# A change to a kernel

A Trainium2 kernel in Tile. Each change is traced through the code before it is run; then its result is given, and at the end why.

## The inputs

From the reference program:

~~~python
D_MODEL = 1024
BATCH = 1
SEQ = 256
DEPTH = 2
D_MIX = D_MODEL
HG_HEADS = 4
HG_DK = 128
HG_DV = 128
HG_W = HG_HEADS * HG_DV
HG_CHUNK = 64
NSA_HEADS = 8
NSA_KV_HEADS = 2
NSA_DH = 64
NSA_G = NSA_HEADS // NSA_KV_HEADS
NSA_W = NSA_HEADS * NSA_DH
KV_W = NSA_KV_HEADS * NSA_DH
CMP_BLOCK = 32
CMP_STRIDE = 16
CMP_HIDDEN = 128
SLC_BLOCK = 64
SLC_TOPK = 16
SLC_Q_BLOCK = 64
WINDOW = 512
Q_BLOCK = 128
FORCE_SCORE = 1e4
ROPE_THETA = 500000.0
ROPE_DIM = NSA_DH // 4
PLE_DIM = 256
RMS_EPS = 1e-6
IN_SPLITS = (HG_W,) * 5 + (NSA_W,) + (KV_W,) * 6 + (3 * NSA_HEADS, NSA_W)
IN_COLS = 5 * HG_W + NSA_W + 6 * KV_W + 3 * NSA_HEADS + NSA_W
N_EVEN = (DEPTH + 1) // 2
N_ODD = DEPTH // 2
LRU_WIDTH = D_MODEL // 2
LRU_HEADS = 8
LRU_HEAD_DIM = LRU_WIDTH // LRU_HEADS
LRU_CONV = 4
LRU_C = 8.0
LRU_MIN_RAD = 0.9
LRU_MAX_RAD = 0.999
SC_WIDTH = D_MODEL // 2
SC_CONV = 3
EVEN_IN = 2 * LRU_WIDTH + 3 * SC_WIDTH
SGU_WIDTH = D_MODEL // 2
SGU_HEADS = 8
CHUNK = 128
FOX_HEADS = 8
def setup_inputs(seed=0):
    out = dict(first_inputs(seed))
    for name, value in second_inputs(seed + 1).items():
        if name != "x":
            out[name + "_2"] = value
    return out
def setup_inputs(seed=0):
    import zlib
    import numpy as np
    out = dict(_drawn_inputs(seed))
    spreads = {}
    factors = {'hgrn_onorm_g': 4.602,
     'nsa_qnorm_g': 8.0,
     'nsa_knorm_g': 8.0,
     'cmp_pe': 4.902,
     'ple_norm_g': 5.378,
     'lru_ba_2': 8.0,
     'lru_bx_2': 5.257,
     'sgu_norm_2': 5.59,
     'fox_bf_2': 4.945,
     'sgu_b_2': 2.892}
    for name, (base, spread) in spreads.items():
        noise = np.random.default_rng([zlib.crc32(name.encode()), seed]).standard_normal(out[name].shape)
        drawn = base * np.exp(spread * noise) if base else spread * noise
        out[name] = __import__('jax').numpy.asarray(drawn.astype(out[name].dtype))
    for name, factor in factors.items():
        out[name] = (out[name] * factor).astype(out[name].dtype)
    return out
~~~

## The kernel

This version passes the check below. Parts that the changes do not touch are left out, as marked.

~~~python
import math
from contextlib import ExitStack
import numpy as np
import concourse.bass as bass
import concourse.tile as tile
from concourse import mybir
from concourse._compat import with_exitstack
F32 = mybir.dt.float32
F32R = mybir.dt.float32r
BF = mybir.dt.bfloat16
U8 = mybir.dt.uint8
AF = mybir.ActivationFunctionType
OP = mybir.AluOpType
AX = mybir.AxisListType.X
P = 128
T = 256
D = 1024
DEPTH = 2
DFF = 2816
NB = DFF // P
NCB = 15
NC = 16
EPS = 1e-6
NEG = -1e30
TINY = 1e-37
RAW, WB = 3, 5
PAIRS = [4 * g + j for j in range(4) for g in range(2)]
IN_GROUPS = [
# ... lines 29 to 35 left out
    ("hq3", [(384, 128)]),
    ("hi", [(1024, 512)]),
    ("hz", [(2048, 512)]),
    ("hgo", [(1536, 512)]),
] + [(f"nz{j}", [(3864 + n * 64, 64) for n in PAIRS[2 * j:2 * j + 2]]) for j in range(4)]
def _pack(w, groups):
    out, offs, at = [], {}, 0
    nk = w.shape[0] // P
    for name, pieces in groups:
        cols = np.concatenate([np.arange(a, a + n) for a, n in pieces])
        out.append(w[:, cols].reshape(nk, P, len(cols)).transpose(1, 0, 2).reshape(P, -1))
        offs[name] = (at, nk, len(cols))
        at += nk * len(cols)
    return np.concatenate(out, axis=1), offs
def _blocks(n, w=P, base=0):
    return [(f"{base}_{j}", [(base + j * w, w)]) for j in range(n)]
ODD_GROUPS = [("f", [(2560, 8)])] + [(f"q{j}", [(1024 + j * P, P)]) for j in range(4)] + \
    [(f"k{j}", [(1536 + j * P, P)]) for j in range(4)] + \
    [("v", [(2048, 512)]), ("g", [(512, 512)])] + [(f"u{j}", [(j * P, P)]) for j in range(4)]
EVEN_GROUPS = [(f"{n}{j}", [(b * 512 + j * P, P)]) for b, n in ((0, "xa"), (1, "ga")) for j in range(4)] + \
    [(f"{n}{j}", [(b * 512 + j * P, P)]) for j in range(4) for b, n in ((2, "cp"), (4, "vb"), (3, "bp"))]
UP_GROUPS = [(f"{n}{b}", [(o + b * P, P)]) for b in range(NB) for n, o in (("g", 0), ("v", DFF))]
DOWN_GROUPS = [("a", [(0, 512)]), ("b", [(512, 512)])]
def _consts():
    f = np.float32
    c = {}
    c["ident"] = np.eye(P, dtype=f)
    m = np.zeros((P, 9, P), f)
    for t in range(P):
        m[: t + 1, 0, t] = 1
        m[t + 1:, 8, t] = 1
        for lv in range(7):
# ... lines 68 to 71 left out
            else:
                m[t + 1:mid, 1 + lv, t] = 1
    c["lev"] = m.reshape(P, -1)
    lm = np.zeros((P, 7, 2, 64), f)
    for lv in range(7):
        w = 64 >> lv
        up = [t for t in range(P) if t % (2 * w) >= w]
        for n, t in enumerate(up):
            s0 = t // (2 * w) * 2 * w
            lm[s0:s0 + w, lv, :, n] = 1
    c["lmask"] = lm.reshape(P, -1)
    u = np.zeros((P, T), f)
    for s in range(P):
        u[s, s:] = 1
    c["cum"] = u
    c["causal"] = np.where(np.arange(P)[None, :] <= np.arange(P)[:, None], 0.0, NEG).astype(f)
    sel = np.zeros((P, 2, 64), f)
    for s in range(P):
        sel[s, s % 2, s // 2] = 1
    c["sel"] = sel.reshape(P, -1)
    inv = np.power(f(500000.0), -np.arange(0, 16, 2, dtype=f) / f(16)).astype(f)
    ang = (np.arange(T, dtype=f)[:, None] * inv[None, :]).astype(f)
    co, si = np.cos(ang).astype(f), np.sin(ang).astype(f)
    rope = np.stack([np.concatenate([co, co], 1), np.concatenate([-si, si], 1)], 1)
    c["rope"] = rope.reshape(2, P, 32).transpose(1, 0, 2).reshape(P, 64)
    end = np.arange(NCB) * 16 + 31
    ok = np.zeros((T, NC), bool)
    ok[:, :NCB] = end[None, :] <= np.arange(T)[:, None]
    ok = ok.reshape(2, P, NC).transpose(1, 0, 2)
    c["cmask"] = np.concatenate([np.where(ok, 0.0, NEG).astype(f).reshape(P, -1), ok.astype(f).reshape(P, -1)], 1)
    oh = np.zeros((P, 8, P), f)
    for h in range(8):
        oh[h, h] = -1
        oh[32 + h, h] = -1
    c["onehot"] = oh.reshape(P, -1)
    r = np.arange(P)
    c["bmask"] = np.concatenate([r[:, None] // 32 == np.arange(4), r[:, None] // NC % 2 == np.arange(2)], 1).astype(f)
    c["sel4"] = np.tile(np.eye(32, dtype=f), (4, 1))
    return c
def _host(i):
    a = {}
    a["x"] = i["x"].reshape(2, P, D)
    a["pT"] = i["p"].reshape(DEPTH, T, 2, P).transpose(0, 3, 2, 1).reshape(DEPTH, P, 2 * T)
    for l in range(DEPTH):
        a[f"win{l}"], offs = _pack(i["w_in"][l], IN_GROUPS)
        rows = np.concatenate([np.arange(512)] + [512 + n * 64 + np.arange(64) for n in PAIRS])
        a[f"wout{l}"], o2 = _pack(i["w_out"][l][rows], DOWN_GROUPS)
        a[f"wpg{l}"], _ = _pack(i["w_pg"][l], DOWN_GROUPS)
        a[f"wpp{l}"], opp = _pack(i["w_pp"][l], DOWN_GROUPS)
        a[f"up{l}"], oup = _pack(i["ffn_up_2"][l], UP_GROUPS)
        w = i["ffn_down_2"][l]
        a[f"down{l}"] = w.reshape(NB, P, D).transpose(1, 0, 2).reshape(P, -1)
    a["ein"], oev = _pack(i["mix0_w_in_2"][0], EVEN_GROUPS)
    a["eout"], _ = _pack(np.roll(i["mix0_w_out_2"][0], 512, axis=0), DOWN_GROUPS)
    a["oin"], ood = _pack(i["mix1_w_in_2"][0], ODD_GROUPS)
    a["oout"], _ = _pack(np.roll(i["mix1_w_out_2"][0], 512, axis=0), DOWN_GROUPS)
    offs = {"win": offs, "out": o2, "pp": opp, "up": oup, "ein": oev, "oin": ood}
    w1 = i["cmp_w1"].reshape(DEPTH, 2, 16, P, P)
    a["cw1"] = w1.transpose(0, 1, 3, 2, 4).reshape(DEPTH, 2, P, 16 * P)
    a["cw2"] = i["cmp_w2"].transpose(0, 2, 1, 3).reshape(DEPTH, P, 2 * 64)
    bd = np.zeros((P, 2, 4, P), np.float32)
    for n, name in enumerate(("lru_wa_2", "lru_wx_2")):
        w = i[name][0]
        for j in range(4):
            bd[:64, n, j, :64] = w[2 * j]
            bd[64:, n, j, 64:] = w[2 * j + 1]
    a["bd"] = bd.reshape(P, -1)
    a["ws"] = i["sgu_w_2"][0].transpose(2, 0, 1).reshape(P, 8 * P)
    cols, at, off = [], 0, {}
    def col(name, x):
        nonlocal at
        off[name] = at
        cols.append(x)
        at += x.shape[1]
    def ch(x):
        return x.reshape(-1, P).T
    col("onorm", i["hgrn_onorm_g"].T)
    pe = i["cmp_pe"].reshape(DEPTH, 2, 16, P).transpose(3, 0, 1, 2).reshape(P, -1)
    col("pe", pe)
    for k in range(4):
        col(f"lcw{k}", ch(i["lru_conv_w_2"][0, k]))
    col("lcb", ch(i["lru_conv_b_2"][0]))
# ... lines 154 to 158 left out
    col("scb", ch(i["sconv_b_2"][0]))
    col("bf", np.pad(i["fox_bf_2"].reshape(8, 1), ((0, P - 8), (0, 0))))
    for l in range(DEPTH):
        for k in range(3):
# ... lines 163 to 172 left out
    ):
        off[name] = at
        rows.append(x.reshape(-1))
        at += x.size
    a["rowp"] = np.concatenate(rows)[None, :]
    offs["row"] = off
    a["lb"] = i["hgrn_lb"].reshape(1, -1)
    a["sgub"] = i["sgu_b_2"][0]
    a["sgun"] = i["sgu_norm_2"].reshape(1, -1)
    gn = np.concatenate([i["norm_g"], i["ple_norm_g"], i["mix0_norm_2"], i["mix1_norm_2"], i["ffn_norm_2"]], axis=0)
    a["gn"] = gn.reshape(-1, 8, P).transpose(2, 0, 1).reshape(P, -1)
    a["gfin"] = i["final_norm_2"].reshape(1, D)
    a["c_stage"] = np.concatenate([tab.pop("lev"), tab.pop("lmask")], axis=1)
    for k, v in tab.items():
        a["c_" + k] = v
    return {k: np.ascontiguousarray(v) for k, v in a.items()}, offs
@with_exitstack
def body(ctx: ExitStack, tc: tile.TileContext, a: dict, offs: dict, out: bass.AP):
    nc = tc.nc
    const = ctx.enter_context(tc.tile_pool(name="const", bufs=1))
    wp = ctx.enter_context(tc.tile_pool(name="wp", bufs=WB))
    xp = ctx.enter_context(tc.tile_pool(name="xp", bufs=2))
    wk = ctx.enter_context(tc.tile_pool(name="wk", bufs=1))
    sm = ctx.enter_context(tc.tile_pool(name="sm", bufs=6))
    pp = ctx.enter_context(tc.tile_pool(name="pp", bufs=1, space=bass.MemoryType.PSUM))
    BUFS = dict(t2=2, lf=4, kT=3, vh=2, pr=2, pts=2, gate=4, s4=4, s1=2, w8=2, kk=1, y=2, nz=2, kN=1, pw=1,
                sm=4, sn=2, ss=4, sr=4, R=2, sh=3, sa=6, sc=6, sf=4,
                acc=3, pA=2, pM=1, pB=1, pC=1)
    def s1(name, dt=F32, tag="s1"):
        return wk.tile([P, 256], dt, tag=tag, name=name, bufs=BUFS[tag])
    def s2(name, dt=F32, tag="t2"):
        return wk.tile([P, 512], dt, tag=tag, name=name, bufs=BUFS[tag])
    def s4(name, dt=F32, tag="s4"):
        return wk.tile([P, 1024], dt, tag=tag, name=name, bufs=BUFS[tag])
    def small(name, n=8, tag="sm"):
        return sm.tile([P, 32], F32, tag=tag, name=name, bufs=BUFS[tag])[:, :n]
    def ps_(name, tag):
        return pp.tile([P, 512], F32, tag=tag, name=name, bufs=BUFS[tag])
    def pacc(name):
        return ps_(name, "acc")
    def dma(o, i):
        nc.sync.dma_start(o, i)
    V, A, G, PE = nc.vector, nc.scalar, nc.gpsimd, nc.tensor
    def act(o, i, f, **kw):
        A.activation(o, i, f, **kw)
    def tt(o, x, y, op):
        V.tensor_tensor(o, x, y, op=op)
    def bc(ap, n):
        return ap.unsqueeze(2).to_broadcast([ap.shape[0], ap.shape[1], n])
    def bm(ap, n):
        return ap.unsqueeze(1).to_broadcast([ap.shape[0], n, ap.shape[1]])
    h = [const.tile([P, D], F32, name=f"h{H}") for H in range(2)]
    gn = const.tile([P, a["gn"].shape[1]], F32, name="gn")
    ident = const.tile([P, P], F32, name="ident")
    dma(ident, a["c_ident"])
    def load_x(H, c):
        dma(h[H][:, c * 512:(c + 1) * 512], a["x"][H][:, c * 512:(c + 1) * 512])
    def rowb(t, name):
        ap = a[name]
        dma(t, bass.AP(tensor=ap.tensor, offset=ap.offset, ap=[[0, P], [1, ap.shape[1]]]))
    lev = const.tile([P, 9 * P], F32R, name="lev")
    lmask = const.tile([P, 7 * P + 4 * P], U8, name="lmask")
    causal = const.tile([P, T], BF, name="causal")
    identb = const.tile([P, P], BF, name="identb")
    cmaskb = const.tile([P, 2, NC], BF, name="cmaskb")
    colp = const.tile([P, a["colp"].shape[1]], F32, name="colp")
    def view(name, *shape):
        o, n = offs["col"]["c_" + name], math.prod(shape)
        ap = colp[:, o:o + n]
        return ap if len(shape) == 1 else ap.rearrange("p (a b) -> p a b", a=shape[0])
    cum, sel, rope = view("cum", T), view("sel", 2, 64), view("rope", 2, 32)
    cmask, bmask, sel4 = view("cmask", 4, NC), view("bmask", 6), view("sel4", 32)
    rowp = const.tile([P, a["rowp"].shape[1]], F32, name="rowp")
    lru = const.tile([P, 16], F32, name="lru")
    ones = const.tile([P, P], F32, name="ones")
    mh = const.tile([P, 8], F32, name="mh")
    lp = {}
    AT = [const.tile([P, 4, P], F32, name=f"AT{H}") for H in range(2)]
    def params():
        dma(colp, a["colp"])
        rowb(rowp, "rowp")
        V.tensor_copy(cmaskb, cmask[:, 0:2, :])
    def masks():
        t = wk.tile([P, 2048], F32, tag="w8", name="stage", bufs=BUFS["w8"])
        dma(t, a["c_stage"])
        act(lev, t[:, :9 * P], AF.Copy)
        V.tensor_copy(lmask[:, :7 * P], t[:, 9 * P:])
        t = s1("causraw")
        dma(t[:, :P], a["c_causal"])
        V.tensor_copy(causal[:, P:], t[:, :P])
        G.memset(causal[:, :P], 0.0)
        G.tensor_copy(lmask[:, 7 * P:].rearrange("p (h t) -> p h t", h=4), bm(ident, 4))
        G.tensor_copy(identb, ident)
        for H in range(2):
            G.memset(AT[H], 0.0)
    G.memset(mh, -0.5)
    G.memset(ones, 1.0)
    def cp(name, j=0, n=1):
        o = offs["col"][name] + j
        return colp[:, o:o + n]
    def wload(name, off, n):
        res = []
        for o in range(0, n, 1024):
            w = min(1024, n - o)
            raw = wp.tile([P, 1024], F32, tag="raw", name="raw", bufs=RAW)
            dma(raw[:, :w], a[name][:, off + o:off + o + w])
            hi = wp.tile([P, 1024], F32R, tag="whi", name="whi")
            lo = wp.tile([P, 1024], F32R, tag="wlo", name="wlo")
            act(hi[:, :w], raw[:, :w], AF.Copy)
            tt(lo[:, :w], raw[:, :w], hi[:, :w], OP.subtract)
            res.append((hi, lo))
        return res
    def wgroup(mat, tab, name, then=None):
        off, nk, n = offs[tab][name]
        per = min(nk, max(1, 1024 // n))
        res = []
        for k in range(0, nk, per):
            c = min(per, nk - k)
            (hi, lo), = wload(mat, off + k * n, c * n)
            res += [(hi[:, j * n:(j + 1) * n], lo[:, j * n:(j + 1) * n]) for j in range(c)]
            if then is not None:
                then(k)
        return res
    def mm(o, l, r, start=True, stop=True):
        PE.matmul(o, l, r, start=start, stop=stop)
    def mm3(o, l, r, start, stop):
        mm(o, l[0], r[0], start, False)
        mm(o, l[0], r[1], False, False)
        mm(o, l[1], r[0], False, stop)
    def xk(x, k, H=None):
        sl = slice(0, T) if H is None else slice(H * P, (H + 1) * P)
        return x[0][:, k, sl], x[1][:, k, sl]
    def proj_both(x, w, name, tag="acc", mid={}, late=False):
        ps = [ps_(f"{name}{H}", tag) for H in range(2)]
        n = len(w)
        for kh in range(2):
            ks = range(kh * n // 2, (kh + 1) * n // 2)
            ids = [(k, H) for H in range(2) for k in ks] if kh and late else [(k, H) for k in ks for H in range(2)]
            for k, H in ids:
                if H == 0 and k in mid:
                    mid[k]()
                mm3(ps[H][:, :w[k][0].shape[1]], xk(x, k, H), w[k], k == 0, k == n - 1)
        return ps
    def proj_fm(o, x, w, ks=range(8)):
        for k in ks:
            mm3(o, w[k], xk(x, k), k == 0, k == 7)
    def new_x(name):
        return (xp.tile([P, 8, T], F32R, tag="xhi", name=name + "hi"),
                xp.tile([P, 8, T], F32R, tag="xlo", name=name + "lo"))
    def split(o, k, sl, src):
        act(o[0][:, k, sl], src, AF.Copy)
        tt(o[1][:, k, sl], src, o[0][:, k, sl], OP.subtract)
    def to_x(x, H, src, gain):
        sl = slice(H * P, (H + 1) * P)
        ps = ps_("xT", "acc")
        for j in range(4):
            PE.transpose(ps[:, j * P:(j + 1) * P], src[:, j * P:(j + 1) * P], ident)
        p3 = ps.rearrange("p (k t) -> p k t", k=4)
        act(x[0][:, :4, sl], p3, AF.Identity, scale=gain)
        V.scalar_tensor_tensor(x[1][:, :4, sl], p3, gain, x[0][:, :4, sl], op0=OP.mult, op1=OP.subtract)
    def rpow(o, v):
        G.tensor_tensor(o, v, mh[:, :v.shape[1]], op=OP.pow)
    class Norm:
        def __init__(self, n, name):
            self.g = gn[:, 8 * n:8 * n + 8]
            self.x = new_x(name)
            self.ss = small("ss", 4, "ss")
            self.early, self.late = [], []
        def part(self, H, c):
            hc = h[H][:, c * 512:(c + 1) * 512]
            def turn():
                ps = ps_("xT", "acc")
                for j in range(4):
                    PE.transpose(ps[:, j * P:(j + 1) * P], hc[:, j * P:(j + 1) * P], ident)
                xs = [[t[:, 4 * c + j, H * P:(H + 1) * P] for j in range(4)] for t in self.x]
                for j in range(4):
                    act(xs[0][j], ps[:, j * P:(j + 1) * P], AF.Copy, scale=self.g[:, 4 * c + j:4 * c + j + 1])
                for j in range(4):
                    V.scalar_tensor_tensor(xs[1][j], ps[:, j * P:(j + 1) * P], self.g[:, 4 * c + j:4 * c + j + 1],
                                           xs[0][j], op0=OP.mult, op1=OP.subtract)
            def square():
                act(s2("jk"), hc, AF.Square, accum_out=self.ss[:, 2 * c + H:2 * c + H + 1])
            if c:
                self.late += [(turn, square)]
            else:
                turn()
                self.early.append(square)
        def turn(self, H):
            self.late[H][0]()
            if H == 0:
                return
            for sq in self.early + [sq for _, sq in self.late]:
                sq()
            v = small("v", 2, "sn")
            tt(v, self.ss[:, 0:2], self.ss[:, 2:4], OP.add)
            V.tensor_scalar(v, v, 1.0 / D, EPS, op0=OP.mult, op1=OP.add)
            r, half, neg = small("r", 2, "sr"), small("rh", 2, "sr"), small("rn", 2, "sr")
            rpow(r, v)
            V.tensor_scalar(half, r, 0.5, None, op0=OP.mult)
            V.tensor_scalar(neg, r, -1.0, None, op0=OP.mult)
            self.rs = [[t[:, H:H + 1] for t in (r, half, neg)] for H in range(2)]
        def turns(self):
            return {1: lambda: self.turn(0), 3: lambda: self.turn(1)}
        def rows(self):
            R = s1("R", tag="R")
            ps = ps_("R", "acc")
            for H in range(2):
                PE.transpose(ps[:, H * P:(H + 1) * P], self.rs[H][0].to_broadcast([P, P]), ident)
            V.tensor_copy(R, ps[:, :T])
            return R
    class Last:
        def __init__(self):
            self.o = []
            self.g = s4("gfin")
            rowb(self.g, "gfin")
            self.ss = [small("ss", 2, "ss") for H in range(2)]
        def part(self, H, c):
            cs = slice(c * 512, (c + 1) * 512)
            act(s2("jk", tag="t2"), h[H][:, cs], AF.Square, accum_out=self.ss[H][:, c:c + 1])
            o = s2("fin", tag="kT")
            tt(o, h[H][:, cs], self.g[:, cs], OP.mult)
            self.o.append(o)
            if c == 0:
                return
            v = small("v", 1, "sn")
            tt(v, self.ss[H][:, 0:1], self.ss[H][:, 1:2], OP.add)
            V.tensor_scalar(v, v, 1.0 / D, EPS, op0=OP.mult, op1=OP.add)
            r = small("r", 1, "sr")
            rpow(r, v)
            act(self.o[-2], self.o[-2], AF.Copy, scale=r)
            V.tensor_scalar(o, o, r, None, op0=OP.mult)
            for c in range(2):
                dma(out[H * P:(H + 1) * P, c * 512:(c + 1) * 512], self.o[c - 2])
    def add_h(H, c, ps):
        sl = slice(c * 512, (c + 1) * 512)
        tt(h[H][:, sl], ps, h[H][:, sl], OP.add)
    def out_proj(mat, y, after):
        for c, nm in enumerate(("a", "b")):
            w = wgroup(mat, "out", nm)
            pj = proj_both(y, w, "po", "pA" if c else "acc", late=c == 1)
            for H in range(2):
                add_h(H, c, pj[H])
                after(H, c)
    def head_rstd(ps, nh, width, scale, bias, tag="t2", st="sm", f=None):
        sq = s2("sq", tag=tag)
        n = nh * width
        act(sq[:, :n], ps, AF.Square, scale=1.0 if f is None else f)
        ss = small("hss", nh, st)
        V.tensor_reduce(ss, sq[:, :n].rearrange("p (h d) -> p h d", h=nh), axis=AX, op=OP.add)
        v = small("hv", nh, st)
        V.tensor_scalar(v, ss, scale, bias, op0=OP.mult, op1=OP.add)
        r = small("hr", nh, st)
        rpow(r, v)
# ... lines 426 to 428 left out
    def attention(H, q, k, pv, extra=None, gate=None):
# ... lines 430 to 432 left out
        nm = small("anm", 8, "sa")
        for part in range(8 // (2 * hb)):
            pt2 = []
            for par in range(2):
                ps = ps_("as", "pA")
                p3 = ps.rearrange("p (h s) -> p h s", h=hb)
                j0 = part * hb
                mm(p3, identb, bm(causal[:, (1 - H) * P:], hb), True, False)
                for j in range(hb):
                    n = 2 * (j0 + j) + par
                    if extra is not None:
                        extra(p3[:, j, :], n, nk)
                    mm(p3[:, j, :], q(n), k(n)[:, :nk], False, j == hb - 1)
                c = slice(par * 4 + j0, par * 4 + j0 + hb)
                V.tensor_reduce(nm[:, c], p3, axis=AX, op=OP.max, negate=True)
                pr = s2("pr", tag="pr")
                pr3 = pr.rearrange("p (h s) -> p h s", h=hb)
                for j in range(hb):
                    i = par * 4 + j0 + j
                    act(pr3[:, j, :], p3[:, j, :], AF.Exp, bias=nm[:, i:i + 1], accum_out=sums[:, i:i + 1])
                f = small("af", 4, "sf")[:, :hb]
                V.reciprocal(f, sums[:, c])
# ... lines 455 to 458 left out
                for j in range(hb):
                    for b in range(H + 1):
                        i = b * hb + j
                        PE.transpose(pt[:, i * P:(i + 1) * P], pr3[:, j, b * P:(b + 1) * P], ident)
                pts = s2("pts", tag="pts")
                V.tensor_copy(pts, pt)
                pt2.append(pts)
            pv(j0, hb, pt2)
    def v3(ap, n=8):
        return ap.rearrange("p (h d) -> p h d", h=n)
    def first_layer(l, nx, nxt, whf=None, lb=None, between=None, masks=lambda: None, then=lambda: None):
        win = lambda nm: wgroup(f"win{l}", "win", nm)
        ro = offs["row"]
        qg = rowp[:, ro["qg"] + l * 64:ro["qg"] + (l + 1) * 64]
# ... lines 473 to 479 left out
        masks()
        halves = lambda t: [t[:, :512], t[:, 512:]]
        F, e = s4("F"), s4("e")
        for H in range(2):
            act(halves(F)[H], pj[H], AF.Copy, scale=rs[H][0])
        act(e, F, AF.Abs)
        kk = s4("kk", tag="kk")
        if lb is None:
            act(e, e, AF.Exp, scale=-1.0)
            act(e, e, AF.Ln, bias=1.0)
            V.scalar_tensor_tensor(kk, F, 0.0, e, op0=OP.max, op1=OP.add)
            V.scalar_tensor_tensor(F, F, 0.0, e, op0=OP.min, op1=OP.subtract)
            act(kk, kk, AF.Exp, scale=-1.0)
        else:
# ... lines 494 to 507 left out
        for f in halves(F):
            lf = (s2("lfh", F32R, "lf"), s2("lfl", F32R, "lf"))
            act(lf[0], f, AF.Copy)
            tt(lf[1], f, lf[0], OP.subtract)
            lfs.append(lf)
        qT = s4("hqT").rearrange("p (j t) -> p j t", j=4)
# ... lines 514 to 522 left out
        for H in range(2):
            kv = s1("kv")
            act(kv, pj[H][:, :256], AF.Copy, scale=rs[H][0])
            for j in range(4):
                for par in range(2):
                    mm(kvp[par * 64:(par + 1) * 64, j, H * 64:(H + 1) * 64], kv[:, j * 64:(j + 1) * 64], sel[:, par, :])
        blks = blocks(l, kvp)
        kns = []
        for H in range(2):
# ... lines 532 to 536 left out
            kn4 = kn.rearrange("p (b g c) -> p b g c", b=2, g=2)
            tt(kn4, kn4, kg[:, 64:].rearrange("p (b c) -> p b c", b=2).unsqueeze(2).to_broadcast([P, 2, 2, 64]), OP.mult)
            rope_heads(v3(kn, 4), v3(kn, 4), 4, H)
            kns.append(kn)
        w = win("hi")
        vh = []
        pj = proj_both(x, w, "hi")
        for H in range(2):
            ps = pj[H]
            v = s2("vh", tag="vh")
            act(v, ps, AF.Copy, scale=rs[H][0])
            vh.append(v)
        ks = []
        for kk in kks:
            pt = ps_("hkT", "pB")
            for n in range(4):
                PE.transpose(pt[:, n * P:(n + 1) * P], kk[:, n * P:(n + 1) * P], ident)
            kT = s2("hkT", tag="kT")
            V.tensor_copy(kT, pt)
# ... lines 556 to 558 left out
        for H, kn in enumerate(kns):
            pt = ps_("kT", "pB")
            for j in range(2):
                PE.transpose(pt[:, j * P:(j + 1) * P], kn[:, j * P:(j + 1) * P], ident)
            V.tensor_copy(kTn[:, :, H * P:(H + 1) * P], pt[:, :T].rearrange("p (j t) -> p j t", j=2))
        ys = [s2("y", tag="y") for H in range(2)]
        Ktop = s2("Ktop", tag="kT")
        for H in range(2):
            o = hgrn(H, lfs[H], ks[H], qT, vh, Ktop)
            r = head_rstd(o, 4, P, 16.0 / P, 16 * EPS, "pr", "sh")
            tt(v3(ys[H], 4), v3(o, 4), bc(r, P), OP.mult)
# ... lines 570 to 577 left out
        for H in range(2):
# ... lines 579 to 583 left out
            qr = s2("qr")
            act(qr, qn, AF.Copy)
            rope_heads(v3(qr), v3(qn), 8, H)
            for dst, src in ((qnT, qn), (qrT, qr)):
                pt = ps_("qT", "pB")
                for j in range(4):
                    PE.transpose(pt[:, j * P:(j + 1) * P], src[:, j * P:(j + 1) * P], ident)
                V.tensor_copy(dst[:, :, H * P:(H + 1) * P], pt.rearrange("p (j t) -> p j t", j=4))
        next(comp)
        for H in range(2):
            ps = pj[H]
            vv = s1("vv")
            act(vv, ps[:, :256], AF.Copy, scale=rs[H][0])
            g = sm.tile([P, 24], F32, tag="g24", name="g24", bufs=3)
            act(g, ps[:, 256:280], AF.Exp, scale=rs[H][2])
# ... lines 599 to 628 left out
        pT = s2("pT", tag="kT")
        dma(pT, a["pT"][l])
        px = tuple(s2(n, F32R, "kT") for n in ("pxh", "pxl"))
        act(px[0], pT, AF.Copy)
        tt(px[1], pT, px[0], OP.subtract)
        px = tuple(t.rearrange("p (k t) -> p k t", k=2) for t in px)
        pw = {}
        for c, nm in enumerate(("a", "b")):
            w = wgroup(f"wpp{l}", "pp", nm)
            pj = proj_both(px, w, "pp")
            for H in range(2):
                ps = pj[H]
                t = s2("pw", tag="lf")
                act(t, ps, AF.Copy, scale=0.5)
                pw[H, c] = t
        for H in range(2):
            to_x(y, H, ys[H], cp("onorm", l))
        for H in range(2):
# ... lines 647 to 653 left out
        nx = Norm(DEPTH + l, "xB")
        out_proj(f"wout{l}", y, nx.part)
        x = nx.x
        nb, nx = nx, nxt()
        for c, nm in enumerate(("a", "b")):
            w = wgroup(f"wpg{l}", "out", nm)
            pj = proj_both(x, w, "pg", "pA" if c else "acc", {} if c else nb.turns(), c == 1)
            for H in range(2):
# ... lines 662 to 665 left out
                tt(h[H][:, sl], t, h[H][:, sl], OP.add)
                nx.part(H, c)
        return nx
    def rope_heads(dst, src, nh, H):
        c, s = rope[:, H, :16], rope[:, H, 16:]
        tA = sm.tile([P, 8, 16], F32, tag="rA", name="rA", bufs=1)[:, :nh]
        tB = sm.tile([P, 8, 16], F32, tag="rB", name="rB", bufs=1)[:, :nh]
        tt(tA, src[:, :, :16], bm(c, nh), OP.mult)
        tt(tB[:, :, :8], src[:, :, 8:16], bm(s[:, :8], nh), OP.mult)
        tt(tB[:, :, 8:], src[:, :, :8], bm(s[:, 8:], nh), OP.mult)
        tt(dst[:, :, :16], tA, tB, OP.add)
    def blocks(l, kvp):
        res = []
        for n in range(2):
            blk = s2("blk", tag="gate").rearrange("p (j g c) -> p j g c", j=16, g=2)
            G.memset(blk[:, :, :, NCB:], 0.0)
            for g in range(2):
                src = kvp[:, 2 * n + g, :]
                src = bass.AP(tensor=src.tensor, offset=src.offset, ap=[src.ap[0], [1, 16], [8, NCB]])
                o = offs["col"]["pe"] + (l * 2 + n) * 16
                tt(blk[:, :, g, :NCB], src, bc(colp[:, o:o + 16], NCB), OP.add)
            res.append(blk.rearrange("p j g c -> p j (g c)"))
        return res
    def compress(l, blks, kg):
        hT = small("hT", 32, "sc")
        hv = small("hv", 32, "sc")
        w2 = wk.tile([P, 2, 64], F32, tag="cw2", name="cw2", bufs=1)
        dma(w2.rearrange("p a b -> p (a b)"), a["cw2"][l])
        hq = []
        for n in range(2):
            w1 = wk.tile([P, 2048], F32, tag="w8", name="cw1", bufs=BUFS["w8"])
# ... lines 697 to 714 left out
        sq = sm.tile([32, 64], F32, tag="ksq", name="ksq", bufs=1)
        ss = small("kss", 1, "sc")[:32]
        act(sq, pk, AF.Square, accum_out=ss)
# ... lines 718 to 721 left out
        kc = sm.tile([32, 2, 64], F32, tag="kc", name="kc", bufs=1)
# ... lines 723 to 728 left out
        VB = wk.tile([P, 2, 64], F32, tag="VB", name="VB", bufs=1)
# ... lines 730 to 733 left out
        kcT = wk.tile([P, 2, NC], F32, tag="kcT", name="kcT", bufs=1)
# ... lines 735 to 739 left out
    def hgrn(H, lf, kT, qT, vh, Ktop):
# ... lines 741 to 752 left out
        for hp in range(2):
            hs = slice(2 * hp, 2 * hp + 2)
            E = wk.tile([P, 8, 2, P], F32, tag="w8", name="E2", bufs=BUFS["w8"])
# ... lines 756 to 763 left out
            for lv in range(7):
                w = 64 >> lv
                X = E[:, lv0 + lv, :, :]
# ... lines 767 to 784 left out
            else:
                tt(E[:, tops], E[:, tops], q[:, hs], OP.mult)
                px = ps_("ptop", "pM")
                for i in range(2):
                    n = 2 * hp + i
                    mm(px[:, i * P:(i + 1) * P], Ktop[:, n * P:(n + 1) * P], E[:, tops, i, :])
                st = s1("stop", tag="pts")
                V.tensor_copy(st, px[:, :256])
                for i in range(2):
                    n = 2 * hp + i
                    sl = slice(n * P, (n + 1) * P)
                    mm(o[:, sl], AT[1][:, n, :], vh[1][:, sl], True, False)
                    mm(o[:, sl], st[:, i * P:(i + 1) * P], vh[0][:, sl], False, True)
        return o
    def nsa(H, qnT, qrT, kTn, vs, kcT, VB, g):
        sl = slice(H * P, (H + 1) * P)
        gates = g.rearrange("p (b j g) -> p b j g", b=3, j=4)
        po = ps_("no", "pC")
        ps = ps_("cs", "pM")[:, :P]
        mm(v3(ps), identb, bm(cmaskb[:, H, :], 8), True, False)
        for j in range(4):
            mm(ps[:, j * 32:(j + 1) * 32], qnT[:, j, sl], kcT, False, j == 3)
        p3 = v3(ps)
        m = small("cm", 8, "sa")
        V.tensor_reduce(m, p3, axis=AX, op=OP.max)
        e = sm.tile([P, 8, NC], F32, tag="ce", name="ce", bufs=1)
        tt(e, p3, bc(m, NC), OP.subtract)
        act(e, e, AF.Exp)
        tt(e, e, bm(cmask[:, 2 + H, :], 8), OP.mult)
        f = small("csum", 8, "sa")
        V.tensor_reduce(f, e, axis=AX, op=OP.add)
# ... lines 816 to 819 left out
        pt = ps_("cpt", "pM")[:, :P]
        PE.transpose(pt, e.rearrange("p h c -> p (h c)"), ident)
        es = s2("ces", tag="pts")
        tt(es.rearrange("p (j t) -> p j t", j=4), bm(pt, 4), bc(bmask[:, :4], P), OP.mult)
        mm(po, VB, es, True, False)
        for br in range(2):
            def pv(j0, hb, pts):
                for b in range(H + 1):
                    for par in range(2):
                        mm(po[par * 64:(par + 1) * 64, j0 * P:(j0 + hb) * P],
                           vs[b][:, br * P + par * 64:br * P + (par + 1) * 64],
                           pts[par][:, b * hb * P:(b + 1) * hb * P], False, br == 1 and j0 + hb == 4 and b == H)
            attention(H, lambda n: qrT[(n % 2) * 64:(n % 2 + 1) * 64, n // 2, sl],
                      lambda n: kTn[(n % 2) * 64:(n % 2 + 1) * 64, br, :], pv, gate=gates[:, 1 + br])
        return po
    def conv_sh(dst, src, w, k):
        V.scalar_tensor_tensor(dst[:, k:], src[:, :T - k], w, dst[:, k:], op0=OP.mult, op1=OP.add)
    def lru_params():
        c, t = lp, s2("lru")[:, :4]
        c["ba"], c["bx"], c["sp"], c["sp2"] = (lru[:, 4 * j:4 * j + 4] for j in range(4))
        V.tensor_scalar(c["ba"], cp("ba", 0, 4), 0.5, None, op0=OP.mult)
        V.tensor_scalar(c["bx"], cp("bx", 0, 4), 0.5, None, op0=OP.mult)
        lam = cp("lam", 0, 4)
        act(t, lam, AF.Abs)
        act(t, t, AF.Exp, scale=-1.0)
        act(t, t, AF.Ln, bias=1.0)
        V.scalar_tensor_tensor(c["sp"], lam, 0.0, t, op0=OP.min, op1=OP.subtract)
        V.tensor_scalar(c["sp2"], c["sp"], 4.0, None, op0=OP.mult)
        V.tensor_scalar(c["sp"], c["sp"], -2.0, None, op0=OP.mult)
    def even_layer(nx, nxt):
        x = nx.x
        win = lambda nm: wgroup("ein", "ein", nm)
        y = new_x("yC")
        pa = [ps_("xa", t)[:, :T] for t in ("pB", "pC", "acc", "acc")]
        wa = [win(f"xa{j}") for j in range(3)]
        for j in range(3):
# ... lines 856 to 861 left out
        R = nx.rows()
        R2 = s1("R2", tag="R")
        tt(R2, R, R, OP.mult)
        bd = wk.tile([P, 1024], F32, tag="w8", name="bd", bufs=BUFS["w8"]).rearrange("p (a b c) -> p a b c", a=2, b=4)
        dma(bd.rearrange("p a b c -> p (a b c)"), a["bd"])
        lr, lt = (s4(n).rearrange("p (j t) -> p j t", j=4) for n in ("lr", "lt"))
        li = s4("li").rearrange("p (j t) -> p j t", j=4)
        xcs = []
        def conv(j):
            xr = s1("xr", tag="lf")
            tt(xr, pa[j], R, OP.mult)
            xc = s1("xc", tag="gate")
            act(xc, xr, AF.Identity, scale=cp("lcw3", j), bias=cp("lcb", j))
            for k in range(1, 4):
                conv_sh(xc, xr, cp(f"lcw{3 - k}", j), k)
            xcs.append(xc)
        def gates(j):
            xc = xcs[j]
            pg = ps_("lg", "pA")
            for n in range(2):
                mm(pg[:, n * T:(n + 1) * T], bd[:, n, j, :], xc)
            act(lr[:, j, :], pg[:, :T], AF.Tanh, scale=0.5, bias=lp["ba"][:, j:j + 1])
            act(li[:, j, :], pg[:, T:], AF.Tanh, scale=0.5, bias=lp["bx"][:, j:j + 1])
            z, z2 = lp["sp"][:, j:j + 1], lp["sp2"][:, j:j + 1]
            act(lt[:, j, :], lr[:, j, :], AF.Tanh, scale=z, bias=z)
            act(lr[:, j, :], lr[:, j, :], AF.Exp, scale=z2, bias=z2)
            V.scalar_tensor_tensor(li[:, j, :], li[:, j, :], 1.0, xc, op0=OP.add, op1=OP.mult)
            V.scalar_tensor_tensor(li[:, j, :], lr[:, j, :], 1.0, li[:, j, :], op0=OP.add, op1=OP.mult)
        def scan():
            act(lt, lt, AF.Sqrt, scale=0.25)
            tt(li, li, lt, OP.mult)
            for n in range(4):
                V.tensor_tensor_scan(lt[:, n, :], lr[:, n, :], li[:, n, :], 0.0, op0=OP.mult, op1=OP.add)
        def gate(j):
            ps = pacc("ga")[:, :T]
            proj_fm(ps, x, win(f"ga{j}"))
            g = s1("lga", tag="t2")
            tt(g, ps, R, OP.mult)
            act(g, g, AF.Gelu_apprx_tanh)
            tt(g, g, lt[:, j, :], OP.mult)
            split(y, 4 + j, slice(0, T), g)
        def short_in(j):
            pc = pacc("cpv")
            proj_fm(pc[:, :T], x, win(f"cp{j}"))
            proj_fm(pc[:, T:], x, win(f"vb{j}"))
            return pc
        def short(j, pc):
# ... lines 909 to 915 left out
            tt(o, o, R, OP.mult)
            pb = ps_("bp", ("pM", "pB", "pC", "pM")[j])[:, :T]
            proj_fm(pb, x, win(f"bp{j}"))
            tt(o, pb, o, OP.mult)
# ... lines 920 to 931 left out
        nx = nxt()
        out_proj("eout", y, nx.part)
        return nx
    def odd_layer(nx, nxt):
        x = nx.x
        win = lambda nm: wgroup("oin", "oin", nm)
        sg = s2("sgun", tag="lf")
        rowb(sg, "sgun")
        t = s4("ohraw")
        dma(t, a["c_onehot"])
        onehot = wk.tile([P, 8 * P], F32R, tag="s4", name="onehot", bufs=BUFS["s4"])
        V.tensor_copy(onehot, t)
        oh = onehot.rearrange("p (h t) -> p h t", h=8)
        ws = s4("ws").rearrange("p (h t) -> p h t", h=8)
        dma(ws.rearrange("p h t -> p (h t)"), a["ws"])
        G.tensor_tensor(ws, ws, bm(cum[:, :P], 8), op=OP.mult)
        w = win("v")
# ... lines 949 to 951 left out
        for H in range(2):
            ps = pj[H]
            v = s2("ovs", tag="vh")
            act(v, ps, AF.Copy, scale=rs[H][0])
            vs.append(v)
        pc = ps_("pc", "pB")[:8, :T]
# ... lines 958 to 962 left out
        act(fe, fe, AF.Exp, scale=-1.0)
        act(fe, fe, AF.Ln, bias=1.0)
        V.scalar_tensor_tensor(fb, fb, 0.0, fe, op0=OP.min, op1=OP.subtract)
        V.tensor_tensor_scan(fe, ones[:8, 0:1].to_broadcast([8, T]), fb, 0.0, op0=OP.mult, op1=OP.add)
        cr = s1("cr", F32R)
        G.memset(cr.bitcast(F32), 0.0)
        act(cr[:8], fe, AF.Copy)
        tt(cr[32:40], fe, cr[:8], OP.subtract)
        qT = s4("oqT").rearrange("p (j t) -> p j t", j=4)
        kT = s4("okT").rearrange("p (j t) -> p j t", j=4)
# ... lines 973 to 980 left out
        def extra(s, n, nk):
            mm(s, oh[:, n, :], cr[:, :nk], False, False)
        for H in range(2):
            sl = slice(H * P, (H + 1) * P)
            po = ps_("fo", "pC")
            def pv(j0, hb, pts):
                for j in range(hb):
                    for b in range(H + 1):
                        for par in range(2):
                            n = 2 * (j0 + j) + par
                            i = b * hb + j
                            mm(po[par * 64:(par + 1) * 64, (j0 + j) * P:(j0 + j + 1) * P], vs[b][:, n * 64:(n + 1) * 64],
                               pts[par][:, i * P:(i + 1) * P], b == 0, b == H)
            attention(H, lambda n: qT[(n % 2) * 64:(n % 2 + 1) * 64, n // 2, sl],
                      lambda n: kT[(n % 2) * 64:(n % 2 + 1) * 64, n // 2, :], pv, extra)
            split(y, slice(0, 4), sl, po.rearrange("p (j t) -> p j t", j=4))
        sb = s2("sgub", tag="pw")
        sap = a["sgub"]
        for par in range(2):
            dma(sb[par * 64:(par + 1) * 64].rearrange("p (j t) -> p j t", j=4),
                bass.AP(tensor=sap.tensor, offset=sap.offset + par * P, ap=[[0, 64], [2 * P, 4], [1, P]]))
        w = win("g")
        pj = proj_both(x, w, "og")
        ms = []
        for H in range(2):
# ... lines 1006 to 1011 left out
            for n in range(8):
                mm(pm[n % 2 * 64:n % 2 * 64 + 64, n // 2 * P:(n // 2 + 1) * P], g[:, n * 64:(n + 1) * 64], ws[:, n, :])
            m = s2("mx", tag="nz")
            tt(m, pm, sb, OP.add)
# ... lines 1016 to 1028 left out
        nx = nxt()
        out_proj("oout", y, nx.part)
        return nx
    def ffn(l, nx, nxt):
        x = nx.x
        po = {(H, c): ps_(f"pd{H}{c}", "pC" if H * c else "acc") for H in range(2) for c in range(2)}
        tags = ("pM", "pB", "pA", "pA")
        up = lambda n, b: wgroup(f"up{l}", "up", f"{n}{b}")
        LEAD = 3
        ups = []
        def rest(b, w, ks):
            proj_fm(ups[b][:, :T], x, w, ks)
            proj_fm(ups[b][:, T:], x, up("v", b))
# ... lines 1042 to 1049 left out
        R = nx.rows()
        hls = []
        def down(b, ids):
            hl = hls[b]
            if b not in dw:
                (dw[b],) = wload(f"down{l}", b * D, D)
            wh, wl = dw[b]
            for H, c in ids:
                sl, cs = slice(H * P, (H + 1) * P), slice(c * 512, (c + 1) * 512)
                mm3(po[H, c], (hl[:, 0, sl], hl[:, 1, sl]), (wh[:, cs], wl[:, cs]), b == 0, b == NB - 1)
        dw = {}
        LAG = 3
        every = [(H, c) for c in range(2) for H in range(2)]
        for b in range(NB):
# ... lines 1064 to 1070 left out
            for n in range(2):
                j = b + n * NB
                src, c = p[:, n * T:(n + 1) * T], gv[:, n, :]
                act(c, src, AF.Identity, scale=cp(f"fcw{l}2", j), bias=cp(f"fcb{l}", j))
                conv_sh(c, src, cp(f"fcw{l}1", j), 1)
                conv_sh(c, src, cp(f"fcw{l}0", j), 2)
            act(gv[:, 0, :], gv[:, 0, :], AF.Silu)
            tt(gv[:, 0, :], gv[:, 0, :], gv[:, 1, :], OP.mult)
            hl = s2("fhl", F32R, "gate").rearrange("p (n t) -> p n t", n=2)
            act(hl[:, 0, :], gv[:, 0, :], AF.Copy)
            tt(hl[:, 1, :], gv[:, 0, :], hl[:, 0, :], OP.subtract)
            hls.append(hl)
            if b >= LAG:
                down(b - LAG, every)
        nx = nxt()
        last = Last() if nx is None else None
        order = every if nx is not None else [(H, c) for H in range(2) for c in range(2)]
        for i in order:
            for b in range(NB - LAG, NB):
                down(b, [i])
            H, c = i
            add_h(H, c, po[i])
            if nx is not None:
                nx.part(H, c)
            else:
                last.part(H, c)
        return nx
    def bound(lb):
        lw = s4("lb")
        rowb(lw, "lb")
        l3 = lw.rearrange("p (n c) -> p n c", n=2)
        mx = s2("lbm", tag="nz")
        tt(mx, lw[:, :512], lw[:, 512:], OP.max)
        tt(l3, l3, bm(mx, 2), OP.subtract)
        act(lw, lw, AF.Exp)
        tt(mx, lw[:, :512], lw[:, 512:], OP.add)
        V.reciprocal(mx, mx)
        lb.extend(s2("lb", tag="kT") for _ in range(2))
        tt(lb[0], l3[:, 1, :], mx, OP.mult)
        V.scalar_tensor_tensor(lb[1], l3[:, 0, :], 0.5, mx, op0=OP.mult, op1=OP.mult)
    def run():
        nx = Norm(0, "xA0")
        load_x(0, 0)
        dma(gn, a["gn"])
        nx.part(0, 0)
        def then(k):
            if k == 0:
                load_x(1, 0)
                nx.part(1, 0)
        whf = wgroup("win0", "win", "hf", then)
        for H in range(2):
            load_x(H, 1)
            nx.part(H, 1)
        params()
        lb = []
        nx = first_layer(0, nx, lambda: Norm(1, "xA1"), whf, masks=masks, then=lambda: bound(lb))
        nx = first_layer(1, nx, lambda: Norm(2 * DEPTH, "xC"), None, lb, lru_params)
        nx = even_layer(nx, lambda: Norm(2 * DEPTH + 2, "xD"))
        nx = ffn(0, nx, lambda: Norm(2 * DEPTH + 1, "xE"))
        nx = odd_layer(nx, lambda: Norm(2 * DEPTH + 3, "xF"))
        ffn(1, nx, lambda: None)
    run()
def kernel(**inputs):
    import concourse.bacc as bacc
    from concourse.bass_utils import run_bass_kernel_spmd
    arrays, offs = _host({k: np.asarray(v) for k, v in inputs.items()})
    nc = bacc.Bacc("TRN2", target_bir_lowering=False, num_devices=1)
    arrays = {f"in_{k}_dram": v for k, v in arrays.items()}
    aps = {k[3:-5]: nc.dram_tensor(k, v.shape, mybir.dt.from_np(v.dtype), kind="ExternalInput").ap()
           for k, v in arrays.items()}
    out = nc.dram_tensor("out_0_dram", (T, D), F32, kind="ExternalOutput").ap()
    with tile.TileContext(nc) as tc:
        body(tc, aps, offs, out)
    r = run_bass_kernel_spmd(nc, [arrays], core_ids=[0])
    return r.results[0]["out_0_dram"].reshape(1, T, D)
~~~

## The check

Each version is built for the chip and then run in the instruction-level simulator with its race detector on. The run must end, and the outputs must be finite and agree with the reference within bounds. A version can fail by a data race, a semaphore race, a deadlock, NaN or inf, wrong values, a read of memory that it has not written, or a refusal by the build. The simulator fills memory that was never written with NaN and refuses most reads of bytes that still belong to an earlier tile. Tile gives a tile its slot at its first write; tiles of one tag take their slots in the order in which the code first writes them, while other ready work may be reordered; a deadlock over slots is found when the kernel is built.

## Change 1, to the kernel above

~~~diff
--- before.py
+++ after.py
@@ -314,11 +314,13 @@
                 mm3(ps[H][:, :w[k][0].shape[1]], xk(x, k, H), w[k], k == 0, k == n - 1)
         return ps
     def proj_fm(o, x, w, ks=range(8)):
+        twice = o.unsqueeze(1).to_broadcast([o.shape[0], 2, T])
         for k in ks:
-            mm3(o, w[k], xk(x, k), k == 0, k == 7)
+            mm(twice, w[k][0], x[2][:, k], k == 0, False)
+            mm(o, w[k][1], x[0][:, k], False, k == 7)
     def new_x(name):
-        return (xp.tile([P, 8, T], F32R, tag="xhi", name=name + "hi"),
-                xp.tile([P, 8, T], F32R, tag="xlo", name=name + "lo"))
+        t = xp.tile([P, 8, 2, T], F32R, tag="x", name=name)
+        return t[:, :, 0, :], t[:, :, 1, :], t
     def split(o, k, sl, src):
         act(o[0][:, k, sl], src, AF.Copy)
         tt(o[1][:, k, sl], src, o[0][:, k, sl], OP.subtract)
@@ -344,7 +346,7 @@
                 ps = ps_("xT", "acc")
                 for j in range(4):
                     PE.transpose(ps[:, j * P:(j + 1) * P], hc[:, j * P:(j + 1) * P], ident)
-                xs = [[t[:, 4 * c + j, H * P:(H + 1) * P] for j in range(4)] for t in self.x]
+                xs = [[t[:, 4 * c + j, H * P:(H + 1) * P] for j in range(4)] for t in self.x[:2]]
                 for j in range(4):
                     act(xs[0][j], ps[:, j * P:(j + 1) * P], AF.Copy, scale=self.g[:, 4 * c + j:4 * c + j + 1])
                 for j in range(4):
~~~

### Trace

1. The diff by hunk.
 - `proj_fm`: builds `twice`, a view of output `o` of shape [rows, 2, 256] with step 0 in the middle dimension. Per k, three 256-column matmuls become one 512-column matmul into `twice` plus one 256-column matmul into `o`.
 - `new_x`: tags `xhi` and `xlo` become one tag `x` of shape [P, 8, 2, 256] F32R. It returns a hi view, a lo view and the whole tile.
 - `Norm.part`: iterates over `self.x[:2]` instead of `self.x`.

2. Space and slots for tag `x`. Before: 8·256·4 = 8192 bytes for each of two tags, times 2 bufs, which is 32768 bytes per partition. After: 8·2·256·4 = 16384 bytes times 2 bufs, again 32768. Both halves were requested together before, so the rotation still holds two x generations. `xp = tc.tile_pool(name="xp", bufs=2)` closes the space question.

3. Do the users of the tuple still find their parts? `xk` reads `x[0][:, k, sl], x[1][:, k, sl]`. `split` and `to_x` write `[0]` and `[1]`. In `Norm.part`, `xs` keeps two entries, hi and lo, for `xs[0][j]` and `xs[1][j]`. The two-entry `px` goes to `proj_both`, which never touches `x[2]`. In the printed calls `proj_fm` gets `nx.x`, a triple. Parts of even_layer, odd_layer and ffn are left out, so any unpacking there is not judged.

4. Are the bytes behind `x[2][:, k]` written before the read? The view is [P, 2, 256]: row 0 is `t[:, k, 0, :]`, written by the ScalarE copies over H=0 and H=1, and row 1 is `t[:, k, 1, :]`, written by `V.scalar_tensor_tensor(xs[1][j], ...)`. For k=0, 3 and 7, the c=0 and c=1 turns cover k 0–3 and 4–7. Same tile, so the dependencies are tracked. Nothing unwritten is read.

5. Operand sizes. The moving operand has 512 columns, the trn2 maximum. The stationary operand `w[k][0]` is [P, 128], or [P, 8] for the `f` group. The output names 2·256 positions over 1024 bytes, inside one bank, also when `o` is `[:, T:]`. The step-0 output dimension is the unusual part. The Trainium skill's TensorE and PSUM material states no ban on it, so a build refusal is possible but has no printed ground.

6. What does the doubled output compute? For k=0 the call is `mm(twice, w[0][0], x[2][:, 0], True, False)`. Columns 0–255 of the stream give W_hi·x_hi into `o[:, 0..255]`, and columns 256–511 give W_hi·x_lo into the same addresses. The trick needs the second half to add to the first. The Trainium skill's PSUM page says a `first_mm` matmul clears the zone's written bits once, then sets bits while overwriting the output data directly. Adding on a set bit belongs to flag 0x0. With start set on the whole instruction, the second visit to column 0 also overwrites.

7. Result of k=0 under that rule: `o` = W_hi[0]·x_lo[0], and W_hi[0]·x_hi[0] is gone. Then `mm(o, w[k][1], x[0][:, k], False, ...)` adds W_lo[0]·x_hi[0], a small correction. The main product of the first 128 of 1024 input channels is missing.

8. Middle and last trips, k=3 and k=7: start is False and the bits are set, so a machine that handles elements in stream order adds both halves. A machine that gathers the old values first and then stores would keep only the lo product, a larger loss. Neither variant restores k=0, so the later trips cannot repair step 7.

9. Does anything else supply the lost term? The old body issued `mm(o, l[0], r[0], start, False)` and then `mm(o, l[0], r[1], False, False)`; start covered only the hi product. No replacement appears in the new body. Could the loss be within bounds? x_lo is the rounding residue of the F32R copy, so the missing term is about one eighth of the contraction, not rounding noise. Among others, it affects `xa`, `ga`, `cp`, `vb`, `bp` and both FFN up projections. The FFN results go through `conv_sh` and Silu to the output.

10. Other failure types. The PSUM bank set is unchanged, since `twice` aliases `o` and is written by TensorE alone. MATMULs run in program order, so the three contributions need no wait among themselves. The values stay finite, and the tile count per tag is unchanged. No deadlock or race follows.

11. Weighing: the storage change and the renamed views close. The certain fault on every schedule, by the stated flag rule, is the start matmul that visits each PSUM column twice and overwrites its own hi product. A refusal of the step-0 output would come earlier but rests on no printed line, and a simulator that adds within a start matmul would let it pass. The forecast is finite but wrong values.

Verdict before the run: it gives wrong values (chance of passing: 23 in 100).

### Result

The version was refused by the build.

~~~text
AssertionError: Matmult output 0 (hq_294): the access pattern [[512, 128], [0, 2], [1, 256]] ([step, count] pairs, steps in elements) names some elements more than once. No semaphore wait can go between two writes of one instruction, and bass does not define which of them stays (an accumulating DMA loses additions). Name each element once, or split the instruction into several, each waiting for the one before to complete.
  line 1128, in run: nx = first_layer(0, nx, lambda: Norm(1, "xA1"), whf, masks=masks, then=lambda: bound(lb))
  line 519, in first_layer: proj_fm(ps[:, i * T:(i + 1) * T], x, win(f"hq{j + i}") if j else whq[i])
  line 319, in proj_fm: mm(twice, w[k][0], x[2][:, k], k == 0, False)
  line 297, in mm: PE.matmul(o, l, r, start=start, stop=stop)
~~~

## Why change 1 failed

Another version passed the same check. Against the failing version (the hunks that bear on the fault; 5 others are left out):

~~~diff
--- before.py
+++ after.py
@@ -314,13 +314,11 @@
                 mm3(ps[H][:, :w[k][0].shape[1]], xk(x, k, H), w[k], k == 0, k == n - 1)
         return ps
     def proj_fm(o, x, w, ks=range(8)):
-        twice = o.unsqueeze(1).to_broadcast([o.shape[0], 2, T])
         for k in ks:
-            mm(twice, w[k][0], x[2][:, k], k == 0, False)
-            mm(o, w[k][1], x[0][:, k], False, k == 7)
+            mm3(o, w[k], xk(x, k), k == 0, k == 7)
     def new_x(name):
-        t = xp.tile([P, 8, 2, T], F32R, tag="x", name=name)
-        return t[:, :, 0, :], t[:, :, 1, :], t
+        return (xp.tile([P, 8, T], F32R, tag="xhi", name=name + "hi"),
+                xp.tile([P, 8, T], F32R, tag="xlo", name=name + "lo"))
     def split(o, k, sl, src):
         act(o[0][:, k, sl], src, AF.Copy)
         tt(o[1][:, k, sl], src, o[0][:, k, sl], OP.subtract)
~~~

The faulty line is `twice = o.unsqueeze(1).to_broadcast([o.shape[0], 2, T])`, used as an output in `mm(twice, w[k][0], x[2][:, k], k == 0, False)`. The message prints the output pattern as `[[512, 128], [0, 2], [1, 256]]`. Each partition gets 2 × 256 = 512 named positions but only 256 distinct elements, because the middle step is 0. Each element is therefore named twice in one instruction. The two visits were meant to add W_hi·x_hi and W_hi·x_lo.

The deciding rule comes from the message: an output must name each element once, since no wait can go between two writes of one instruction and which write stays is undefined. The builder refuses at the first `proj_fm` call it traces, an `hq` projection in `first_layer`, while the instruction is being built. Start flags, values and schedule play no part.

In the printed hunk the repair restores `mm3(o, w[k], xk(x, k), k == 0, k == 7)`. That issues three matmuls per k into `o`, each naming its 256 columns once. The hi and lo products now meet through separate accumulating instructions. This cures the fault rather than silencing the check. The separate `xhi` and `xlo` tiles return with it, but the joined tile `x` is not what the message objects to.

On a chip. The build refuses this version, so no program exists and nothing reaches a chip.

The trace in hindsight. Step 5 had the right place and let it go: it called the step-0 output "the unusual part" and set it aside because the TensorE and PSUM material states no ban. It granted that a build refusal was possible, but gave it little weight because those pages were silent. The Trainium skill's page on DMA warns against a destination pattern that names an element more than once, with a step of 0 as its example. That rule is about DMAs, so it does not prove the matmul refusal, but it names the same hazard. Counting 512 named against 256 distinct elements would have raised it.

Step 10 is wrong that the three contributions need no wait because MATMULs run in program order. Two of them sit inside one instruction, where that order says nothing. Steps 6 and 7 turn the `first_mm` description into a certain loss, though it does not describe a second visit within one instruction; that is not run. Step 9's list omits the `hq` projections, which the message shows come first. Step 11 ranked values above a refusal that is met earlier.

To carry over. When a change puts a broadcast or step-0 view on the output side of a matmul, count named against distinct elements: this builder refuses an output that names an element more than once, even where accumulation is intended.
